# A change to a kernel

A Trainium2 kernel in raw Bass. Each change is traced through the code before it is run; then its result is given, and at the end why.

## The inputs

From the reference program:

~~~python
D_MODEL = 1024
BATCH = 1
SEQ = 256
DEPTH = 1
HEAD_DIM = 64
A_HEADS = 8
DIL_PATTERNS = ((128, 1), (512, 4), (2048, 16))
DIL_BLOCK = 128
B_HEADS = 8
B_KV_HEADS = 2
B_GROUP = B_HEADS // B_KV_HEADS
CMP_LEN = 32
CMP_STRIDE = 16
CMP_HIDDEN = 128
SEL_BLOCK = 64
SEL_TOPN = 16
SEL_Q_CHUNK = 64
CMP_OVERLAP = (1.0, 2.0, 2.0, 2.0, 1.0)
WIN_LEN = 512
WIN_BLOCK = 128
N_BRANCH = 3
REL_BUCKETS = 32
REL_MAX_DIST = 2048
N_HEADS_TOTAL = A_HEADS + B_HEADS
FFN_HIDDEN = ((-(-8 * D_MODEL // 3)) + 255) // 256 * 256
RMS_EPS = 1e-6
A_WIDTH = A_HEADS * HEAD_DIM
B_WIDTH = B_HEADS * HEAD_DIM
KV_WIDTH = B_KV_HEADS * HEAD_DIM
GATE_WIDTH = B_HEADS * N_BRANCH
IN_SPLITS = (A_WIDTH, A_WIDTH, A_WIDTH, B_WIDTH, KV_WIDTH, KV_WIDTH, KV_WIDTH, KV_WIDTH, KV_WIDTH, KV_WIDTH, GATE_WIDTH)
IN_WIDTH = sum(IN_SPLITS)
SCALE = HEAD_DIM ** -0.5
DEPTH_2 = 2
GRID_W = 64
CTX_LEN = 256
ATT_HEADS = 8
ATT_HEAD_DIM = 64
ATT_QK_DIM = ATT_HEADS * 2 * ATT_HEAD_DIM
Q_BLOCK = 128
def setup_inputs(seed=0):
    out = dict(first_inputs(seed))
    for name, value in second_inputs(seed + 1).items():
        if name != "x":
            out[name + "_2"] = value
    return out
def setup_inputs(seed=0):
    import zlib
    import numpy as np
    out = dict(_drawn_inputs(seed))
    spreads = {}
    factors = {'norm1_g': 6.628,
     'rel_bias': 3.438,
     'cmp_k_b1': 8.0,
     'cmp_v_b1': 8.0,
     'norm2_g': 3.781,
     'norm_f_g': 2.703,
     'norm_mix_g_2': 3.022,
     'conv_b_2': 8.0,
     'ssd_d_2': 8.0,
     'ssd_norm_g_2': 5.019,
     'lambda_q1_2': 3.237,
     'lambda_k1_2': 8.0,
     'lambda_q2_2': 6.235,
     'lambda_k2_2': 7.09,
     'attn_subln_g_2': 6.591}
    for name, (base, spread) in spreads.items():
        noise = np.random.default_rng([zlib.crc32(name.encode()), seed]).standard_normal(out[name].shape)
        drawn = base * np.exp(spread * noise) if base else spread * noise
        out[name] = jnp.asarray(drawn.astype(out[name].dtype))
    for name, factor in factors.items():
        out[name] = (out[name] * factor).astype(out[name].dtype)
    return out
~~~

## The kernel

This version passes the check below. Parts that the changes do not touch are left out, as marked.

~~~python
import math
from contextlib import ExitStack
import numpy as np
import concourse.bass as bass
from concourse import mybir
S = 256
T = 512
D = 1024
P = 128
KC = D // P
HD = 64
NEG = -1.0e30
# ... lines 13 to 20 left out
SSD_X = SSD_Z + DI
SSD_B = SSD_X + DI
SSD_C = SSD_B + 1024
# ... lines 24 to 31 stand in the diff
C_END = 1218
PARAM_ROWS = {
    "norm1_g": (0, 0), "norm2_g": (0, 8), "norm_f_g": (0, 16), "mix0": (0, 24), "mix1": (0, 32),
# ... lines 35 to 40 left out
GEMMS = {"wout1": 8, "ffn1": 2 * FC1, "down1": 8}
# ... lines 42 to 44 left out
SEGMENTS = {"wout1": 1, "down1": 2, "wout20": 2, "f20": 2, "wout21": 1, "f21": 0}
ALONE = {"down1": 2, "wout20": 2, "f20": 2, "wout21": 2, "f21": 2}
NORMS = {"wout1": 0, "down1": 1, "wout20": 2, "f20": 3, "wout21": 4, "f21": 5}
MID = {("ffn1", 8): (0, 2), ("down1", 2): (0, 4), ("wout20", 0): (0, 8), ("f10", 2): (1, 0), ("f10", 5): (1, 2),
       ("f10", 6): (1, 4), ("wout21", 0): (1, 8)}
# ... lines 50 to 62 stand in the diff
QUICK = []
QUICK += [("fu", 0, 0)] + [(x, n, 0) for n in range(1, FC1 // 2) for x in ("fg", "fu")]
DOWN = len(QUICK)
QUICK += [("down1", n, b) for n in range(4) for b in range(3)]
MERGE, WOUT, F1, F2, END = [], [], [], [], []
for _l in range(2):
    MERGE.append(len(QUICK))
    QUICK += [(f"{x}{_l}", p, b) for p in range(4) for x in ("ga", "gs", "so", "ao") if p or x in ("so", "ao")
              for b in range(1 + (x == "so"))]
    WOUT.append(len(QUICK))
# ... lines 73 to 79 left out
LAST_BLOCK = {"so0": 1, "so1": 1, "down1": 2, "f20": 3, "f21": 3}
def layer_of(j):
    return int(j >= MERGE[1])
def quick_keys(j):
    ph, n, b = QUICK[j]
    if ph in ("f20", "f21"):
        pair = [(ph, n, 4 * k + b) for k in range(2)]
    elif ph == "down1":
        pair = [(ph, n, 3 * k + b) for k in range(2)]
    elif ph in ("fg", "fu"):
        pair = [("ffn1", n, 2 * k + (ph == "fu")) for k in range(2)]
    elif ph[:2] in ("f1", "wo"):
        pair = [(ph, n // 2, 2 * (n % 2) + k) for k in range(2)]
    else:
        pair = [("merge", layer_of(j), 2 * n + k, ph[:2] + str(b) * (ph[:2] == "so")) for k in range(2)]
    return pair + [(ph + "sums", n, b, k) for k in range(2)]
# ... lines 96 to 102 left out
def quick_banks(g):
    ph, n, _ = next(QUICK[j] for j in range(len(QUICK)) if quick_group(j) == g)
# ... lines 105 to 112 left out
    elif ph in ("down1", "f20"):
# ... lines 114 to 119 left out
def quick_depth(j):
    return 3 if QUICK[j][0] == "down1" and QUICK[j][2] == 2 else 4
def third_at(j):
    return 2 * P if QUICK[j][0] == "f21" else 0
# ... lines 124 to 133 left out
def tokens_of(j):
    ph, n, b = QUICK[j]
    of = {"ga0": "xn0", "gs0": "xn0", "ga1": "xn1", "gs1": "xn1", "fu": "fg"}.get(ph, ph)
    return of, n if ph in ("ga0", "gs0", "so0", "ao0") else 0, b
TOKEN_SUMS = []
# ... lines 139 to 144 stand in the diff
    of, n, b, _ = TOKEN_SUMS[k]
    return any(job[0] == of and job[2] == b for job in TOKEN_SUMS[:k])
# ... lines 147 to 168 left out
WIDE = {"A0v": ((0, 1024, P), (P, 2816, 24)), "C": ((0, 2048, S),), "BQ0": ((0, 1536, S),), "BQ1": ((0, 1792, S),),
        "BS": ((0, 2304, S),), "BV": ((0, 2560, S),)}
MIXER = ["A0q", "A0k"] + list(WIDE) + [f"A{_i}{_t}" for _i in (1, 2, 3) for _t in "qkv"]
def state_parts(l):
    parts = []
    for i, ch in enumerate(YORDER[l]):
        for d, order in enumerate((FWD, BWD)):
            if order.index(ch):
                parts.append((i, d, order.index(ch)))
# ... lines 178 to 211 left out
def weight_tiles(a):
# ... lines 213 to 215 left out
    tiles = []
    def col(key, w, at, n=P, k0=0, k1=KC):
        tiles.append((key, [((0, k1 - k0, 0, n), w[:, k0:k1, at:at + n])]))
    def ada(l, u):
        w = chunked(a["ada_w_2"][l])
        for j in range(4):
            tiles.append((("ada", l, u, j), [(None, w[:, 2 * j:2 * j + 2, 512 * u:512 * u + 512])]))
    def pair(where, at):
        if at in where:
# ... lines 225 to 227 left out
    def beside(ph, step):
        if (ph, step) in BESIDE:
            l, u, j = BESIDE[ph, step]
# ... lines 231 to 238 stand in the diff
        else:
            col(x, w1, int(x[1]) * P + 512 * "qkv".index(x[2]))
    half = [a["w_out"][0][512 + 256 * g:768 + 256 * g, :].rearrange("(c p) n -> p c n", p=64) for g in range(2)]
    for i in range(2):
        for t in range(4):
            at = (4 * i + t) * P
            tiles.append((("wout1", i, t), [((0, 4, 0, P), wo[:, 0:4, at:at + P])] +
                          [((4, 4, 0, P, 64 * g), half[g][:, :, at:at + P]) for g in range(2)]))
    pair(GAP, "wout1")
    for i in range(FC1 // 2):
        for n in range(2):
            for k in range(2):
                col(("ffn1", i, 2 * k + n), wu if n else wg, (2 * i + k) * P)
            if i + n:
                tiles += [(key, []) for key in quick_keys(2 * i + n - 1)[2:]]
# ... lines 254 to 264 stand in the diff
        ao, so, wo2 = chunked(a["w_attn_o_2"][l]), chunked(a["w_ssd_o_2"][l]), chunked(a["w_out_2"][l])
        m1, m2 = chunked(a["w_mlp1_2"][l]), chunked(a["w_mlp2_2"][l])
# ... lines 267 to 275 left out
        source = {"ga": (wi, GATE_A), "gs": (wi, GATE_S), "ao": (ao, 0), "so": (so, 0), "wo": (wo2, 0)}
        for i in range(2):
            for x in ("ga", "gs"):
                col(("merge", l, i, x), wi, source[x][1] + i * P)
        for j in range(MERGE[l], F1[l]):
            ph, n, b = QUICK[j]
            x = ph[:2]
            if j == WOUT[l]:
                for t in range(2):
                    col((ph, 0, t), wo2, t * P)
            for k, key in enumerate(quick_keys(j)):
                if k < 2:
# ... lines 288 to 297 stand in the diff
                col((f"f1{l}", i, t), m1, (4 * i + t) * P)
                beside(f"f1{l}", 4 * i + t)
                if t % 2 and i + t > 1:
                    tiles += [(key, []) for key in quick_keys(F1[l] + 2 * i + t // 2 - 1)[2:]]
        for i in range(4):
            for b in range(4):
                for n in (b, 4 + b):
                    col((f"f2{l}", i, n), m2, P * (2 * i + n // 4), P, 8 * b, 8 * b + 8)
                tiles += [(key, []) for key in quick_keys(F2[l] + 4 * i + b)[2:]]
        pair(GAP, f"f2{l}")
    return tiles
def units_diff(layer):
    return [(h, qt, 0 if qt < 2 else S, T if qt < 2 else S) for h in range(8) for qt in range(2 if layer else 4)]
def build(nc, a, out):
# ... lines 312 to 315 left out
    tiles = weight_tiles(a)
    number, full_at, landed = {}, [], [0] * SLOTS
    for n, (key, parts) in enumerate(tiles):
        number[key] = n
        landed[n % SLOTS] += 16 * len(parts)
        full_at.append(landed[n % SLOTS])
# ... lines 322 to 324 left out
    with ctx:
# ... lines 326 to 331 left out
        W = sb("W", [P, SLOTS, KC, P])
        BIG = sb("BIG", [P, 16384])
        TMP = sb("TMP", [P, 12800])
# ... lines 335 to 374 left out
        yz, attT, mT = carve(BIG, (16, T), (KC, T), (KC, T))
        csb, ec, zs = carve(BIG[:, 8192:], (4, 2, 4, P), (4, 4, P), (2, 2, T))
        hid2, = carve(BIG, (FFC, T))
        (tabs, ssq, xs, xc, _, xcd, cbm, btm, mt, H, ysq) = carve(
# ... lines 379 to 388 left out
        def flat_of(v):
            return v.rearrange("p a b -> p (a b)")
        def quarter(at, of=TMP):
            return of[:, at:at + 4 * S].rearrange("p (c n) -> p c n", c=4)
        def eighth(at, of=TMP):
            return of[:, at:at + 4 * P].rearrange("p (c n) -> p c n", c=4)
        kept7 = [TMP[:, 1536 + 1024 * k:2560 + 1024 * k] for k in range(2)]
        piece_at = lambda k: quarter(512 + 1024 * k)
# ... lines 397 to 406 stand in the diff
                  ("down1", 0): [half_at(9, 1), half_at(10, 0), half_at(10, 1)],
                  ("down1", 1): [half_at(3, 0), half_at(3, 1), half_at(0, 1)],
                  ("down1", 2): [half_at(4, 0), half_at(4, 1), half_at(5, 0)]}
        t_pair = [[piece_at(k) for k in of] for of in ((3, 6, 7), (8, 9, 10))]
        tz = [[piece_at(k) for k in of] for of in ((0, 3, 4), (5, 6, 7), (8, 9, 10), (11, 1))]
        tz[3].append(quarter(6 * T, flat_of(xnT[:, :, :])))
        slot_full = [sem(f"slot_full{s}") for s in range(SLOTS)]
        slot_used = [sem(f"slot_used{s}") for s in range(SLOTS)]
# ... lines 415 to 431 left out
        u_sc, u_mx, u_ex, u_pn, u_tp, u_pt, u_pv, u_out = (
            {k: sem(f"{k}_{x}") for k in ("att",)}
# ... lines 434 to 451 left out
        q_s, q_v, q_t, q_p1, q_p2, q_p7, q_rel = (
            sem(f"quick_{x}") for x in ("weights_summed", "weights_summed_by_vector", "tokens_summed", "first_kept", "second", "seventh", "read"))
        g_before, at = {}, 0
        for ph, n in GEMMS.items():
# ... lines 456 to 466 left out
        def job_of(s):
            return JOBS.index(STEPS[s][0])
# ... lines 469 to 477 left out
        def end(eng):
            eng.drain()
            eng.sem_inc(phase_done, 1)
# ... lines 481 to 484 left out
        def made(eng, key):
            n = number[key]
            eng.wait_ge(slot_used[n % SLOTS], n // SLOTS + 1)
        def slot_of(key):
            return W[:, number[key] % SLOTS, :, :]
        def quick_weights(eng, j):
            *pair, k1, k2 = quick_keys(j)
            for key in pair:
                eng.wait_ge(slot_full[number[key] % SLOTS], full_at[number[key]])
            for key in (k1, k2):
                eng.wait_ge(slot_used[number[key] % SLOTS], number[key] // SLOTS)
            return [slot_of(key) for key in (*pair, k1, k2)]
        def quarters(k):
            of, _, b, j = TOKEN_SUMS[k]
            H, K, l = quick_half(j), quick_depth(j), layer_of(j)
            x = {"so": yz, "ao": attT, "wo": mT1 if l else mT, "f2": hid2, "do": hid1}.get(of[:2], xnT)
            at = 8 * b
            if (of, b) in t_half:
                t = [v[:, 0:K, :] for v in t_half[of, b]]
            elif of in ("f20", "f21"):
                t = tz[b]
            else:
                n = k - sums_job(MERGE[0])
# ... lines 508 to 514 stand in the diff
            if ph[:2] == "so":
                return flat((mT, mT1)[layer_of(j)][:, 2 * n:2 * n + 2, :])
            if ph[:2] == "ao":
# ... lines 518 to 520 left out
            return kept7[{"ga": 0, "gs": 1, "wo": n % 2, "f1": (n + 1) % 2, "f2": 1, "do": 1}[ph[:2]]][:, 0:width]
# ... lines 522 to 525 left out
        def wide_tile(key, n=2):
            s = number[key] % SLOTS
# ... lines 528 to 532 left out
        def scaled_until(ph, c, m=0):
# ... lines 534 to 540 left out
        def _(sp):
            for t in range(2):
                sp.dma_start(xin[:, t, :], a["x"][0, t * P:(t + 1) * P, :]).then_inc(in_x[t], 16)
            for n, (key, parts) in enumerate(tiles):
                s = n % SLOTS
                if n >= SLOTS:
                    sp.wait_ge(slot_used[s], n // SLOTS)
                if key in WIDE and n + 1 >= SLOTS:
                    sp.wait_ge(slot_used[s + 1], (n + 1) // SLOTS)
# ... lines 550 to 567 left out
        def _(pool):
# ... lines 569 to 600 left out
            pool.wait_ge(p_done, ends.index("B23") + 1)
# ... lines 602 to 619 left out
            def weights(j):
                if by_vector(j):
                    return
                wa, wb, w1, w2 = quick_weights(pool, j)
                K = quick_depth(j)
# ... lines 625 to 629 left out
                nc.gpsimd.tensor_tensor(w2[:, 0:K, :], wa[:, K:2 * K, :], w1[:, 4:4 + K, :], ALU.subtract).then_inc(q_s, 1)
# ... lines 631 to 633 left out
            for l in range(2):
# ... lines 635 to 660 left out
                for g in range(NG):
# ... lines 662 to 672 left out
                    for t in range(2):
# ... lines 674 to 678 left out
                        nc.gpsimd.tensor_tensor(ssq[:, 0:nt], (ysq[:, 0, 0:nt] if g == 0 else ssq[:, 0:nt]),
                                                ysq[:, t, 0:nt], ALU.add).then_inc(ssd["acc"], 1)
# ... lines 681 to 684 left out
                for j in range(MERGE[l], END[l] + 1):
                    weights(j)
                    if j == MERGE[0] + 5:
# ... lines 688 to 690 left out
                        pool.wait_ge(n_x, scaled_until("down1", KC - 1, 1))
# ... lines 692 to 697 left out
        def _(act):
# ... lines 699 to 701 left out
            def row_copies(l, u):
                n = 6 * l + u // 2
                columns = T
                if (l, u) in SUMMED:
                    act.wait_ge(ada_rowed, SUMMED.index((l, u)) + 1)
# ... lines 707 to 763 left out
            def keep(x):
                act.wait_ge(p_done, ends.index(x) + 1)
# ... lines 766 to 856 left out
            def first_kept(j):
# ... lines 858 to 862 left out
                if QUICK[j][0] in ("fg", "fu") and QUICK[j][1] >= 2:
                    act.wait_ge(g_free, 4 + g_before["ffn1"] + 4 * (QUICK[j][1] - 1))
                H = quick_half(j)
                copy(kept_at(j)[:, 0:H], PS[quick_banks(quick_group(j))[0]][:, 0:H]).then_inc(q_p1, 1)
# ... lines 867 to 1104 left out
        def _(pe):
            mm = nc.tensor.matmul
            def tile(key):
                n = number[key]
                pe.wait_ge(slot_full[n % SLOTS], full_at[n])
                return W[:, n % SLOTS, :, :]
            def give(last, key):
                last.then_inc(slot_used[number[key] % SLOTS], 1)
# ... lines 1113 to 1167 left out
            def first_sums(ph, m):
                def of():
# ... lines 1170 to 1173 left out
                return of
# ... lines 1175 to 1181 left out
            def gap(ph, m, n):
# ... lines 1183 to 1194 left out
                if ph == "down1":
                    mm(PS[6][:, 0:S], ones, flat(diag1), start=True, stop=True).then_inc(r1_ps, 1)
                ada_rows(l, u + 1, range(2, 4))
            def scaled(ph):
# ... lines 1199 to 1206 stand in the diff
            for t in range(2):
                pe.wait_ge(in_x[t], 16)
# ... lines 1209 to 1222 left out
            def free_bank(x):
                n = ends.index(x)
                if n >= 2:
                    evicted(ends[n - 2])
            def piece(x):
# ... lines 1228 to 1268 left out
                    both = wide_tile("BS", 4).rearrange("p (a k n) -> p k a n", a=2, n=S)[:, :, :, P:S]
# ... lines 1270 to 1312 left out
                if x == end_of:
                    pe.drain()
                    pe.sem_inc(p_done, 1)
            def opened(key):
                pe.wait_ge(slot_full[number[key] % SLOTS], full_at[number[key]])
# ... lines 1318 to 1368 left out
            def values(s):
# ... lines 1370 to 1374 left out
                job = job_of(s)
                out = PS[6 + job % 2]
                if job >= 2:
                    pe.wait_ge(s_job, job - 1)
# ... lines 1379 to 1400 left out
            def first_outputs():
                for n, job in enumerate(JOBS):
                    k = int(job[1]) + 4 * (job[0] == "B")
                    pe.wait_ge(s_job, n + 1)
                    for t in range(4):
# ... lines 1406 to 1409 left out
                        w = W[:, number["wout1", 0, t] % SLOTS, :, :]
# ... lines 1411 to 1414 left out
                        yield
# ... lines 1416 to 1418 left out
            for s in range(len(STEPS) + 2):
# ... lines 1420 to 1424 left out
                for _ in range(EARLY.get(s, (0, 0))[0]):
                    next(early)
                if s >= 2:
                    values(s - 2)
                for _ in range(EARLY.get(s, (0, 0))[1]):
                    next(early)
# ... lines 1431 to 1434 left out
            for _ in early:
                pass
            def quick(j):
                ph, n, b = QUICK[j]
                ka, kb, k1, k2 = quick_keys(j)
                w1, w2, wb = slot_of(k1), slot_of(k2), slot_of(kb)
# ... lines 1441 to 1447 stand in the diff
                    for c in range(K):
                        done = mm(PS[bank][:, third + half * H:third + half * H + H], w[:, at + c, :], x[:, c, :],
                                  start=first and opens and c == 0, stop=last and closes and c == K - 1)
                    return done
# ... lines 1452 to 1467 left out
                if ph == "down1" and n == 0:
                    pe.wait_ge(g_free, 4 + g_before["ffn1"] + 2 * min(8 * b + 8, FC1))
# ... lines 1470 to 1472 left out
                seventh(bank_a, 0, wa, 0, b11, opens=True)
                seventh(bank_a, 1, wa, K, b21, closes=True).then_inc(q_p2, 1)
# ... lines 1475 to 1480 left out
                pe.wait_ge(q_t, sums_before(job) + 2)
                give(seventh(bank_d, 0, w1, 4, t2, opens=True, closes=bank_c != bank_d), ka)
                bank_free(2)
                if g == quick_group(MERGE[l]):
# ... lines 1485 to 1491 stand in the diff
                    first_sums(ph, 2 if l else 4)()
                give(seventh(bank_b, 0, w2, 0, b22, closes=True), k2)
# ... lines 1494 to 1498 left out
            for n in range(2):
                product([("ffn1", 0, 2 * n)], PS[5 + n][:, 0:S], x1, ready=None if n else scaled("wout1"))
            ada_columns(*GAP["wout1"])
            for j in range(MERGE[0]):
                quick(j)
                ph, n, b = QUICK[j]
                if ph == "fu" and ("ffn1", n) in MID:
                    sum_rows(*MID["ffn1", n])
                if quick_last(j) and (ph, n) in MID:
                    sum_rows(*MID[ph, n])
            gap("down1", 4, T)
            for l in range(2):
# ... lines 1511 to 1631 left out
                pe.sem_inc(dt_pe, 1)
# ... lines 1633 to 1747 left out
                        w = tile(("merge", l, i, t))
# ... lines 1749 to 1801 left out
                pe.wait_ge(q_rel, 3 * quick_group(WOUT[l] - 2) + 3)
# ... lines 1803 to 1838 left out
        def _(dve):
# ... lines 1840 to 1843 left out
            def adds(l, u):
# ... lines 1845 to 1853 left out
                V.tensor_tensor(modc[:, l, 4 * u:4 * u + 8, 0:m].rearrange("p (u t) m -> p u t m", u=2), columns,
                                prmT[:, 1, 48 * l + 4 * u:48 * l + 4 * u + 8].rearrange("p (u t) -> p u t", u=2)
                                .unsqueeze(3).to_broadcast([P, 2, 4, m]), ALU.add).then_inc(ada_added, 1)
# ... lines 1857 to 1869 left out
            def sums(ph, step):
                if (ph, step) not in BESIDE:
                    return
                l, u, j = BESIDE[ph, step]
                pair = (l, u - u % 2)
                q, n = SUMMED.index(pair), number["ada", l, u, j]
                if q >= 2 and u == pair[1] and j == 0:
                    dve.wait_ge(ada_kept, 6 * SUMMED[q - 2][0] + SUMMED[q - 2][1] // 2 + 1)
                dve.wait_ge(slot_full[n % SLOTS], full_at[n])
                w = wide_slot(n % SLOTS)
                for k in range(2):
                    if j + k:
                        dve.drain()
                    for m in range(conditions(pair)):
                        dst = asum[:, q % 2, conditions(pair) * (u % 2) + m, :]
                        c = cact[:, 2 * j + k, 2 + m:3 + m]
                        if j + k == 0:
                            last = V.tensor_scalar(dst, w[:, 0, :], c, None, ALU.mult)
                        else:
                            last = V.scalar_tensor_tensor(out=dst, in0=w[:, k, :], scalar=c, in1=dst,
                                                          op0=ALU.mult, op1=ALU.add)
                last.then_inc(slot_used[n % SLOTS], 1)
# ... lines 1892 to 1932 left out
            dve.sem_inc(g_free, 4)
# ... lines 1934 to 1942 left out
            for c in range(KC):
# ... lines 1944 to 1946 left out
                if c == 3:
                    dve.wait_ge(in_line, 48)
                    dve.wait_ge(line_ps, 1)
                    V.tensor_tensor(lines_b, PS[7][0:16, 0:LINE], lines_c, ALU.add).then_inc(line_sb, 1)
            def windows(x):
                g = int(x[1])
                dve.wait_ge(*kept_of("pos"))
                dve.wait_ge(p_done, ends.index(x) + 1)
# ... lines 1955 to 2054 left out
            V.tensor_reduce(small[:, 8:12], lamt[:, :, :], AX.X, ALU.add).then_inc(set_s, 1)
# ... lines 2056 to 2059 left out
            for l in range(2):
                init = 0.8 - 0.6 * math.exp(-0.3 * l)
                V.tensor_scalar(small[:, 20 + l:21 + l], small[:, 16 + l:17 + l], init, None, ALU.subtract)
                V.tensor_scalar(small[:, 24 + l:25 + l], prm(f"subln{l}"), 1.0 - init, None, ALU.mult)
            end(dve)
            def last_key(ph, i, n, t):
                return (ph, i, {"down1": 3 * t + 2, "f20": 4 * t + 3, "f21": 4 * t + 3}.get(ph, t))
            def summed(ph, c, n):
# ... lines 2068 to 2072 left out
                last = V.tensor_tensor(ssum[:, 0:n], xnT[:, 0, 0:n] if c == 1 else ssum[:, 0:n], xnT[:, c, 0:n], ALU.add)
                if c == KC - 1 - ALONE.get(ph, 1):
                    last.then_inc(n_acc, 1)
            def residual(ph, times, n, n_tok, gate, l=0):
                wide_sum = T if ph in ("wout1", "down1") else n_tok
                for i in range(times):
                    for t in range(n):
# ... lines 2080 to 2086 left out
                        for m, lo, hi in segments(n_tok):
                            h = hT[:, span(c, 1), lo:hi]
                            ps = (PS[t // 2][:, (t % 2) * S:(t % 2) * S + S] if early else PS[4 + t][:, lo:hi]).unsqueeze(1)
                            if gate is None:
                                last = V.tensor_tensor(h, ps, h, ALU.add)
                            else:
                                last = V.scalar_tensor_tensor(out=h, in0=ps, scalar=modc[:, l, span(c + gate, 1), m:m + 1]
                                                              .rearrange("p a b -> p (a b)"),
                                                              in1=h, op0=ALU.mult, op1=ALU.add)
# ... lines 2096 to 2098 left out
                            V.tensor_scalar(xnT[:, c, S:T], hT[:, c, 0:S], prm("final", k=c), None, ALU.mult)\
                                .then_inc(n_hg, 1)
                        if t == 0:
# ... lines 2102 to 2116 stand in the diff
                dve.drain()
# ... lines 2118 to 2124 stand in the diff
            def used(j):
                made(dve, quick_keys(j)[3])
            def gained(c, m, part, gate, H, l):
                h = hT[:, c, m * H:m * H + H]
                if gate == UNGATED:
                    return V.tensor_tensor(h, part, h, ALU.add)
                return V.scalar_tensor_tensor(out=h, in0=part, scalar=modc[:, l, gate + c, 0 if l else m:1 if l else m + 1],
                                              in1=h, op0=ALU.mult, op1=ALU.add)
            def combined(j, gate=None):
                g, n, H, at, l = quick_group(j), QUICK[j][1], quick_half(j), third_at(j), layer_of(j)
                bank_a, bank_d, bank_c, bank_b = quick_banks(g)
                whole = kept_at(j)
                c11, both, c22 = whole[:, 0:H], whole[:, H:3 * H], whole[:, 3 * H:4 * H]
# ... lines 2138 to 2140 left out
                if bank_d == bank_c:
                    dve.wait_ge(q_p7, j + 1)
                V.tensor_tensor(c22, c11, PS[bank_d][:, 0:H], ALU.add)
                V.tensor_tensor(c11, c11, PS[bank_a][:, H:2 * H], ALU.add).then_inc(q_rel, 1)
                dve.wait_ge(q_p7, j + 1)
                dve.drain()
                V.tensor_tensor(u4u3, c22.unsqueeze(1).to_broadcast([P, 2, H]),
                                PS[bank_c][:, at:at + 2 * H].rearrange("p (a n) -> p a n", a=2), ALU.add)
                dve.drain()
                V.tensor_tensor(c22, both[:, H:2 * H], PS[bank_c][:, at:at + H], ALU.add).then_inc(q_rel, 1)
                if gate is not None:
                    gained(2 * n, 0, c11, gate, H, l)
                    dve.drain()
                    gained(2 * n + 1, 1, c22, gate, H, l)
                used(j)
                dve.drain()
                V.tensor_tensor(both, both, PS[bank_b][:, 0:2 * H], ALU.add).then_inc(q_rel, 1)
                if gate is not None:
                    dve.drain()
                    gained(2 * n, 1, both[:, 0:H], gate, H, l).then_inc(g_free, 1)
                    gained(2 * n + 1, 0, both[:, H:2 * H], gate, H, l).then_inc(g_free, 1)
            def weights_summed(j):
                if not by_vector(j):
                    return
                wa, wb, w1, w2 = quick_weights(dve, j)
                K = quick_depth(j)
                V.tensor_tensor(w1[:, 0:K, :], wb[:, 0:K, :], wb[:, K:2 * K, :], ALU.add)
                dve.drain()
                V.tensor_tensor(wb[:, 0:K, :], wa[:, 0:K, :], wb[:, 0:K, :], ALU.subtract)
                V.tensor_tensor(w1[:, 4:4 + K, :], w1[:, 0:K, :], wa[:, 0:K, :], ALU.subtract)
                dve.drain()
                V.tensor_tensor(w2[:, 0:K, :], wa[:, K:2 * K, :], w1[:, 4:4 + K, :], ALU.subtract).then_inc(q_v, 1)
# ... lines 2173 to 2176 left out
            sums_of_tokens = tokens_summed(0)
            for _ in range(3):
                next(sums_of_tokens)
            made(dve, ("ffn1", 0, 2))
# ... lines 2181 to 2186 stand in the diff
                sums("ffn1", j)
                combined(j)
                if ph == "fu":
                    dve.wait_ge(g_mid, i + 1)
                    dve.drain()
# ... lines 2192 to 2201 stand in the diff
                ph, n, b = QUICK[j]
                if j + 1 < MERGE[0]:
                    weights_summed(j + 1)
                if b == 0 and n:
# ... lines 2206 to 2213 stand in the diff
            mid = FC1
            for l in range(2):
                nt = wide(l)
# ... lines 2217 to 2220 left out
                def conv(g, t):
# ... lines 2222 to 2225 left out
                    for k in (0, 1, 3, 4):
                        lo, hi = max(0, 2 - k), S - max(0, k - 2)
                        last = V.scalar_tensor_tensor(out=acc[:, :, lo:hi], in0=raw[:, :, lo + k - 2:hi + k - 2],
                                                      scalar=tap(l, g, t, k), in1=acc[:, :, lo:hi],
                                                      op0=ALU.mult, op1=ALU.add)
# ... lines 2231 to 2242 left out
                def carried(g, step):
                    R("states", 3 * g + step + 1)
                    ps = PS[6 + step % 2][:, :].rearrange("p (d c) -> p d c", d=2)
                    if step == 0:
                        V.tensor_copy(H[:, :, 0, :], ps).then_inc(ssd["h"], 1)
                        return
                    for d, chunks in enumerate((FWD, BWD)):
                        V.tensor_tensor(H[:, d, step, :].rearrange("p (h e) -> p h e", e=HD),
                                        H[:, d, step - 1, :].rearrange("p (h e) -> p h e", e=HD),
                                        per_head(3, chunks[step], d, g), ALU.mult)
                    dve.drain()
                    V.tensor_tensor(H[:, :, step, :], H[:, :, step, :], ps, ALU.add).then_inc(ssd["h"], 1)
# ... lines 2255 to 2265 left out
                def rope(h):
# ... lines 2267 to 2277 left out
                    V.tensor_tensor(qk[:, h % 2, :, 0:S], qk[:, h % 2, :, 0:S], qkt[:, :, :], ALU.add).then_inc(roped, 1)
# ... lines 2279 to 2315 left out
                V.tensor_tensor(tabs[:, 1, :, :], PS[3][:, 0:256].rearrange("p (c h) -> p c h", c=4), tabs[:, 2, :, :],
                                ALU.subtract).then_inc(dt_dve, 1)
# ... lines 2318 to 2320 left out
                for g in range(NG):
# ... lines 2322 to 2365 left out
                    for t in range(2):
                        R("ychunk", n_ch * (g + 1))
                        y = yz[:, 2 * g + t, 0:nt]
                        V.tensor_tensor(y, y, PS[2 + t][:, 0:nt], ALU.add)
                    dve.drain()
                    for t in range(2):
                        y = yz[:, 2 * g + t, 0:nt]
                        V.tensor_tensor(y, y, zs[:, g % 2, t, 0:nt], ALU.mult).then_inc(ssd["y1"], 1)
                dve.wait_ge(cs_out, 16 * (l + 1))
                name = f"att{l}"
# ... lines 2376 to 2382 stand in the diff
                    V.tensor_scalar(otm[:, qt, h, :], PS[7][:, qt * P:(qt + 1) * P], cola[:, s % 4, 4:5], None, ALU.mult)\
                        .then_inc(u_out["att"], 1)
                for s, (h, qt, k0, nk) in enumerate(us):
# ... lines 2386 to 2397 left out
                    V.scalar_tensor_tensor(out=Pa[:, s % 2, 0, 0:nk], in0=Pa[:, s % 2, 1, 0:nk], scalar=c[:, 6:7],
                                           in1=Pa[:, s % 2, 0, 0:nk], op0=ALU.mult, op1=ALU.add).then_inc(u_pn["att"], 1)
                    if s == 0:
                        dve.wait_ge(ssd_sum, l + 1)
                        V.tensor_scalar(ssq[:, 0:nt], PS[6][:, 0:nt], 1.0 / DI, EPS, ALU.mult, ALU.add).then_inc(ssd_ms, 1)
                    if h < 7 and qt == nq - 1 and l == 1:
# ... lines 2404 to 2410 stand in the diff
                V.tensor_scalar(oss[:, 0:nq, :], oss[:, 0:nq, :], 1.0 / P, EPS, ALU.mult, ALU.add).then_inc(o_ms, 1)
                dve.wait_ge(o_rt, l + 1)
# ... lines 2413 to 2421 left out
                                        PS[2 * (qt % 2) + half][:, :].rearrange("p (h q) -> p h q", h=4),
                                        small[:, 24 + l:25 + l], None, ALU.mult).then_inc(o_kept, 1)
# ... lines 2424 to 2442 stand in the diff
                    if quick_last(j):
                        combined(j)
                    if ph[:2] == "so" and b == 1:
# ... lines 2446 to 2451 left out
                    if ph[:2] == "ao":
# ... lines 2453 to 2455 left out
                        V.tensor_tensor(pair, pair, kept_at(j), ALU.add).then_inc(m_free, 2)
                k = sums_job(WOUT[l])
                dve.drain()
                last_sums_of_wout = tokens_summed(k)
                for _ in range(3):
                    next(last_sums_of_wout)
# ... lines 2462 to 2464 left out
                for t in range(2):
                    made(dve, (wout, 0, t))
                    if t:
                        for _ in last_sums_of_wout:
# ... lines 2469 to 2472 left out
                for j in range(WOUT[l], F1[l]):
# ... lines 2474 to 2496 left out
                for j in range(first1, final + 1):
# ... lines 2498 to 2500 left out
                    if ph == f1:
                        sums(f1, 2 * n)
                        sums(f1, 2 * n + 1)
                        if n % 2 == 0:
                            between(f1, n // 2 - 1)
                    if ph == f1 and n in (13, 15):
                        dve.wait_ge(g_free, 4 + g_before[f1] + 4 * (n - 11))
                        all_summed(k + (n - 13) // 2)
                    if ph == f2 and n == 0 and b < 2:
                        used(first2 - 1)
                        dve.wait_ge(g_free, 4 + g_before[f1] + 8 * (b + 3))
                        all_summed(k + 2 + b)
# ... lines 2513 to 2536 left out
    "attn_subln_g_2", "w_attn_o_2", "w_ssd_o_2", "w_out_2", "norm_mlp_g_2", "w_mlp1_2", "w_mlp2_2", "final_norm_g_2",
]
# ... lines 2539 to 2545 stand in the diff
        aps[name] = nc.dram_tensor(f"in_{name}", value.shape, mybir.dt.from_np(value.dtype), kind="ExternalInput").ap()
    out = nc.dram_tensor("out_0", (1, S, D), mybir.dt.float32, kind="ExternalOutput").ap()
# ... lines 2548 to 2550 left out
~~~

## The check

Each version is built for the chip and then run in the instruction-level simulator with its race detector on. The run must end, and the outputs must be finite and agree with the reference within bounds. A version can fail by a data race, a semaphore race, a deadlock, NaN or inf, wrong values, a read of memory that it has not written, or a refusal by the build. The simulator fills memory that was never written with NaN and refuses most reads of bytes that still belong to an earlier tile.

## Change 1, to the kernel above

~~~diff
--- before.py
+++ after.py
@@ -24,8 +24,7 @@
 SSD_DT = SSD_C + 1024
 GATE_A = SSD_DT + 64
 GATE_S = GATE_A + D
-SLOTS = 12
-SKIPPED = "skipped"
+SLOTS = 14
 LINE = 383
 C_ID, C_UP, C_LO, C_ONE, C_PERM = 0, 128, 256, 384, 512
 C_COS, C_SIN, C_CMP, C_SEL, C_STK = 640, 896, 1152, 1182, 1186
@@ -50,13 +49,18 @@
 def parts_of(pair):
     return [(pair[0], pair[1] + k, j) for k in range(2) for j in range(4)]
 BESIDE = {}
-for _ph, _steps, _parts in (("ffn1", range(1, 17, 2), parts_of((0, 2))), ("ffn1", (17, 19, 21), parts_of((0, 4))[:3]),
-                            ("down1", range(5), parts_of((0, 4))[3:]), ("merge0", range(8), parts_of((0, 8))),
+for _ph, _steps, _parts in (("ffn1", range(1, 17, 2), parts_of((0, 2))), ("ffn1", (17,), parts_of((0, 4))[:1]),
+                            ("down1", range(7), parts_of((0, 4))[1:]), ("merge0", range(8), parts_of((0, 8))),
                             ("f10", range(24), parts_of((1, 0)) + parts_of((1, 2)) + parts_of((1, 4))),
                             ("merge1", range(8), parts_of((1, 8)))):
     for _s, _part in zip(_steps, _parts):
         BESIDE[_ph, _s] = _part
 SUMMED = sorted(MID.values())
+def merge_step(l, ph, n, b):
+    x = ph[:2]
+    if l == 0:
+        return 2 * n + (x == "ao") if x == "ao" or x == "so" and b == 0 else None
+    return 3 * (n - 1) + ("ga", "so", "ao").index(x) if n and x in ("ga", "so", "ao") and b == 0 else None
 def conditions(pair):
     return 1 if pair[0] == 1 and pair[1] >= 4 else 2
 GAP = {"wout1": (0, 0), "down1": (0, 6), "wout20": (0, 10), "f20": (1, 6), "wout21": (1, 10)}
@@ -139,6 +143,8 @@
 for _j in range(len(QUICK)):
     if tokens_of(_j) not in [_job[:3] for _job in TOKEN_SUMS]:
         TOKEN_SUMS.append((*tokens_of(_j), _j))
+_at = [_job[0] for _job in TOKEN_SUMS].index("ao1")
+TOKEN_SUMS[_at:_at + 2] = TOKEN_SUMS[_at + 1], TOKEN_SUMS[_at]
 def sums_job(j):
     return [job[:3] for job in TOKEN_SUMS].index(tokens_of(j))
 def sums_again(k):
@@ -231,8 +237,6 @@
             w = chunked(a["ada_w_2"][l])
             tiles.append((("ada", l, u, j), [(None, w[:, 2 * j:2 * j + 2, 512 * u:512 * u + 512])]))
     for x in MIXER:
-        if x == "BS":
-            tiles += [((SKIPPED, k), []) for k in range(2)]
         if x in WIDE:
             tiles.append((x, [(("wide", at, n), w1[:, :, col0:col0 + n]) for at, col0, n in WIDE[x]]))
             tiles.append((x + "+", []))
@@ -254,11 +258,10 @@
             beside("ffn1", 2 * i + n)
     for i in range(4):
         for b in range(3):
+            beside("down1", 3 * i + b)
             for k in (b, 3 + b):
                 col(("down1", i, k), wd, P * (2 * i + k // 3), P, 8 * b, min(8 * b + 8, FC1))
             tiles += [(key, []) for key in quick_keys(DOWN + 3 * i + b)[2:]]
-            if b:
-                beside("down1", 2 * i + b - 1)
     pair(GAP, "down1")
     for l in range(2):
         wi = chunked(a["w_in_2"][l])
@@ -288,10 +291,7 @@
                     col(key, source[x][0], source[x][1] + (2 * n + k) * P, P, 8 * b, 8 * b + 8)
                 else:
                     tiles.append((key, []))
-            if x == "so" and b == 0:
-                beside(f"merge{l}", 2 * n)
-            if x == "ao":
-                beside(f"merge{l}", 2 * n + 1)
+            beside(f"merge{l}", merge_step(l, ph, n, b))
         pair(GAP, f"wout2{l}")
         for i in range(8):
             for t in range(4):
@@ -397,10 +397,10 @@
         half_at = lambda k, h: eighth(512 + 1024 * k + 512 * h)
         mT1, = carve(flat_of(mT), (KC, S))
         t_first = [quarter(1024 * k, flat_of(mT)) for k in (1, 2, 3)]
-        t_half = {("so1", 0): [eighth(2048 + 512 * k, flat_of(mT)) for k in range(3)],
-                  ("so1", 1): [half_at(6, 1), half_at(7, 0), half_at(7, 1)],
+        beside_yz = [yz[:, 4 * i:4 * i + 4, S + P * m:S + P * m + P] for i in range(4) for m in range(2)]
+        t_half = {("so1", 0): beside_yz[0:3], ("so1", 1): beside_yz[3:6],
                   ("ao1", 0): [half_at(k, 1) for k in (8, 9, 10)],
-                  ("xn1", 0): [half_at(3, 0), half_at(3, 1), half_at(6, 0)],
+                  ("xn1", 0): beside_yz[6:8] + [eighth(2048, flat_of(mT))],
                   ("wout21", 0): [half_at(k, 0) for k in (8, 9, 10)],
                   ("f11", 0): [half_at(k, 0) for k in (8, 9, 10)],
                   ("fg", 0): [half_at(8, 0), half_at(8, 1), half_at(9, 0)],
@@ -508,7 +508,8 @@
                 t = t_pair[1] if of == "f10" else t_pair[(n - 1) % 2] if n else t_first
             if of == "f21":
                 t = [v.rearrange("p c n -> p (c n)")[:, 0:4 * H].rearrange("p (c n) -> p c n", c=4) for v in t]
-            return (*(x[:, at + K * i:at + K * i + K, H * m:H * m + H] for i in range(2) for m in range(2)), *t)
+            b11, x12, b21, b22 = (x[:, at + K * i:at + K * i + K, H * m:H * m + H] for i in range(2) for m in range(2))
+            return b11, x12, b21, b22, *t, eighth(2560, flat_of(mT)) if of == "xn1" else x12
         def kept_at(j):
             ph, n, _ = QUICK[j]
             width = 4 * quick_half(j)
@@ -1199,8 +1200,6 @@
                 return lambda k: pe.wait_ge(n_x, scaled_until(ph, k))
             def shifted(ph):
                 return lambda k: pe.wait_ge(n_sh, 8 * (NORMS[ph] - 1) + k + 1)
-            for k in range(2):
-                pe.sem_inc(slot_used[number[SKIPPED, k] % SLOTS], 1)
             pe.wait_ge(in_id, 16)
             pe.wait_ge(in_n1, 16)
             nc.tensor.transpose(PS[6][:, 0:8], rows[0:8, 0, :], ident[0:8, 0:8]).then_inc(g1_t, 1)
@@ -1441,7 +1440,7 @@
                 g, first, last = quick_group(j), quick_first(j), quick_last(j)
                 bank_a, bank_d, bank_c, bank_b = quick_banks(g)
                 job = sums_job(j)
-                b11, b12, b21, b22, t1, t2, t4 = quarters(job)
+                b11, _, b21, b22, t1, t2, t4, t3 = quarters(job)
                 H, K, l = quick_half(j), quick_depth(j), layer_of(j)
                 f1 = f"f1{l}"
                 def seventh(bank, half, w, at, x, opens=False, closes=False, third=0):
@@ -1485,7 +1484,7 @@
                     pe.wait_ge(m_sig, 16 * l + 4)
                 give(seventh(bank_c, 0, w1, 0, t1, opens=bank_c != bank_d, third=third_at(j)), k1)
                 pe.wait_ge(q_t, sums_before(job + 1))
-                seventh(bank_c, 1, wb, 0, b12, closes=True, third=third_at(j)).then_inc(q_p7, 1)
+                seventh(bank_c, 1, wb, 0, t3, closes=True, third=third_at(j)).then_inc(q_p7, 1)
                 bank_free(3)
                 give(seventh(bank_b, 1, wb, K, t4, opens=True), kb)
                 if j in (F1[l] - 1, END[l], MERGE[0] - 1):
@@ -2102,15 +2101,15 @@
                             between(ph, i - 1)
                         sums(ph, c)
             def tokens_summed(k):
-                b11, b12, b21, b22, t1, t2, t4 = quarters(k)
+                b11, x12, b21, b22, t1, t2, t4, t3 = quarters(k)
                 if sums_again(k):
-                    V.tensor_tensor(t2, b12, b11, ALU.add).then_inc(q_t, 1)
+                    V.tensor_tensor(t2, x12, b11, ALU.add).then_inc(q_t, 1)
                     dve.drain()
                     V.tensor_tensor(t1, b22, t2, ALU.subtract).then_inc(q_t, 1)
                     yield
                     V.tensor_tensor(t4, b21, t2, ALU.subtract).then_inc(q_t, 1)
                     return
-                V.tensor_tensor(t1, b12, b11, ALU.subtract).then_inc(q_t, 1)
+                V.tensor_tensor(t1, x12, b11, ALU.subtract).then_inc(q_t, 1)
                 dve.drain()
                 yield
                 V.tensor_tensor(t2, b22, t1, ALU.subtract).then_inc(q_t, 1)
@@ -2118,7 +2117,7 @@
                 yield
                 V.tensor_tensor(t4, b21, t2, ALU.subtract).then_inc(q_t, 1)
                 yield
-                V.tensor_tensor(b12, b22, b12, ALU.subtract).then_inc(q_t, 1)
+                V.tensor_tensor(t3, b22, x12, ALU.subtract).then_inc(q_t, 1)
             def all_summed(k):
                 for _ in tokens_summed(k):
                     pass
@@ -2181,6 +2180,12 @@
             for _ in sums_of_tokens:
                 pass
             adds(*GAP["wout1"])
+            def down_sums():
+                for k in (1, 2):
+                    dve.drain()
+                    yield from tokens_summed(k)
+                    yield
+            sums_of_hidden = down_sums()
             for j in range(DOWN):
                 ph, i, _ = QUICK[j]
                 weights_summed(j + 1)
@@ -2192,10 +2197,8 @@
                     gates = kept7[i % 2][:, 0:2 * S]
                     V.tensor_tensor(flat(hid1[:, 2 * i:2 * i + 2, :]), gates, kept_at(j), ALU.mult).then_inc(g_free, 4)
                     between("ffn1", i - 1)
-                    if i in (8, 9):
-                        dve.drain()
-                        all_summed(i - 7)
-            sums("ffn1", DOWN)
+                    for _ in range((i >= 4) + (i == 10)):
+                        next(sums_of_hidden)
             dve.drain()
             all_summed(3)
             for j in range(DOWN, MERGE[0]):
@@ -2206,8 +2209,7 @@
                     summed(ph, 2 * n - 2, T)
                     summed(ph, 2 * n - 1, T)
                     between(ph, n - 1)
-                if b:
-                    sums(ph, 2 * n + b - 1)
+                sums(ph, j - DOWN)
                 if quick_last(j):
                     combined(j, UNGATED)
             normed("down1", T, lambda c, m: acol[:, 0, c, m:m + 1])
@@ -2376,7 +2378,12 @@
                 nq = nt // P
                 us = units[name]
                 job0 = sums_job(MERGE[l])
-                first_token_sums = tokens_summed(job0)
+                early_jobs = [job0] + [job0 + 1, job0 + 2] * l
+                def early_sums():
+                    for k in early_jobs:
+                        yield from tokens_summed(k)
+                        yield
+                first_token_sums = early_sums()
                 def out_of(s):
                     h, qt = us[s][0:2]
                     dve.wait_ge(u_pv["att"], 32 * l + s + 1)
@@ -2404,7 +2411,7 @@
                         rope(h + 1)
                     if s:
                         out_of(s - 1)
-                    if (10 if l else 20) <= s < (14 if l else 24):
+                    if (4 if l else 20) <= s < (16 if l else 24):
                         next(first_token_sums, None)
                 out_of(len(us) - 1)
                 dve.wait_ge(o_sq, 32 * l + len(us))
@@ -2424,19 +2431,18 @@
                 dve.wait_ge(ssd_rt, l + 1)
                 V.reciprocal(ssq[:, 0:nt], ssq[:, 0:nt])
                 dve.drain()
-                for k in (1, 2):
-                    all_summed(job0 + k)
-                sums(f"merge{l}", 0)
+                for k in (job0 + 3,) if l else (job0 + 1, job0 + 2):
+                    all_summed(k)
+                if l == 0:
+                    sums("merge0", 0)
                 weights_summed(MERGE[l])
                 for j in range(MERGE[l], WOUT[l]):
                     ph, p, b = QUICK[j]
                     pair = flat((mT, mT1)[l][:, 2 * p:2 * p + 2, :])
-                    if ph[:2] == "so" and b == 0 and p:
-                        sums(f"merge{l}", 2 * p)
-                    if ph[:2] == "ao":
-                        sums(f"merge{l}", 2 * p + 1)
+                    if l or p or ph[:2] == "ao":
+                        sums(f"merge{l}", merge_step(l, ph, p, b))
                     k = sums_job(j) + 1
-                    if k >= job0 + 3 and TOKEN_SUMS[k][3] == j + 1 < WOUT[l]:
+                    if l == 0 and k >= job0 + 3 and TOKEN_SUMS[k][3] == j + 1 < WOUT[l]:
                         used(TOKEN_SUMS[k - 1][3] - 1)
                         all_summed(k)
                     weights_summed(j + 1)
@@ -2539,7 +2545,7 @@
 def kernel(**inputs):
     import concourse.bacc as bacc
     from concourse.bass_utils import run_bass_kernel_spmd
-    nc = bacc.Bacc("TRN2", target_bir_lowering=False, num_devices=1)
+    nc = bacc.Bacc("TRN2", target_bir_lowering=False, num_devices=1, dynamic_dma_scratch_size=8192)
     arrays, aps = {}, {}
     for name, value in [(n, np.ascontiguousarray(inputs[n])) for n in NAMES] + list(constants().items()):
         arrays[f"in_{name}"] = value
~~~

### Trace

1. Hunks in order.
- `SLOTS` 12 to 14, `SKIPPED` gone: `W`, `slot_full`, `slot_used`, every `number[...] % SLOTS`.
- `BESIDE`: ffn1 keeps 17 of 17/19/21; down1 becomes `range(7)` with `parts_of((0, 4))[1:]`. New `merge_step`.
- `TOKEN_SUMS`: ao1 exchanged with its successor.
- MIXER loses the two empty tiles before BS.
- Tile order: the down1 side tile precedes its step's weights; merge side tiles go by `merge_step`.
- `t_half`: so1 and xn1 move to `beside_yz` and mT.
- `quarters` returns eight values with `t3`; PE `quick` and DVE `tokens_summed` follow; PE's two skipped increments go.
- DVE: `down_sums` spread over ffn1; sums calls moved; layer 1's early sums cover three jobs.
- `dynamic_dma_scratch_size=8192`.

2. Space. A slot is KC*P*4 = 8*128*4 = 4096 bytes per partition, so two add 8192. The Trainium skill (SBUF) puts the DMA-descriptor scratch at 16 KiB per partition; 8192 instead gives back 8192. Net growth is 0 bytes. The visible weight loads come from `sp`, which generates descriptors in hardware and needs no SBUF ring. Four semaphores are added (two per list); their total is in left-out lines.

3. Do wide tiles stay contiguous? MIXER numbering, starting at 0 on the printed lines: A0q 0, A0k 1, A0v 2-3, C 4-5, BQ0 6-7, BQ1 8-9, BS 10-11, BV 12-13. `wide_tile("BS", 4)` needs four adjacent slots: 10..13 out of 14, no wrap. Formerly the two skipped tiles moved BS to 12, slot 0. The removed `sem_inc` on `slot_used[number[SKIPPED, k] % SLOTS]` belonged to tiles that no longer exist, so each slot's count is again one use per tile.

4. Side tiles, ffn1 and down1. FC1 = 22, so DOWN = 1 + 2*10 = 21. ffn1 steps 1..15 odd carry (0,2), step 17 the first part of (0,4), down1 steps 0..6 the other seven: eight in all. DVE calls `sums("ffn1", j)` for j 0..20, which reaches 17; the dropped `sums("ffn1", DOWN)` was step 21, now empty. `sums(ph, j - DOWN)` visits 0..11. PE's `sum_rows(0, 4)` follows down1 n=2, whose last step is 8, after step 6.

5. Can the down1 order deadlock? With the side tile of step j at n0: wa, wb, k1, k2 at n0+1..n0+4, the next side tile n0+5, the next weights n0+6..n0+9. Even while n0 is still held, n0+9 is within 14 and does not need slot n0. It replaces n0-5, the side tile of j-1, already summed by DVE. n0+8 replaces n0-6, k2 of j-2, which PE frees; PE at j-2 needs banks released by `combined` of earlier groups and token sums, all issued earlier on DVE. No cycle. At the entry, side tile 0 is summed at j=21 and the tiles of 21 come just behind it: same distances.

6. Merge steps. Layer 0: so/b=0 gives 2n and ao gives 2n+1, as before; step 0 is summed before the loop and `if l or p or ph[:2] == "ao"` excludes a repeat. Layer 1: n=1 ga 0, so 1, ao 2; n=2 gives 3, 4, 5; n=3 gives 6, 7, and 8, which is not in BESIDE. gs and so/b=1 give None, and both `beside` and `sums` ignore a key not in BESIDE. "wo" keys also give None. DVE sums step j at the start of j and its tile follows k2 of j, before j+1's weights: the consumer order equals the tile order.

7. Spread hidden sums. nexts: i=4..9 one each, i=10 two, total 8. `down_sums` yields three times in each `tokens_summed` plus once: 4+4 = 8. Job 1 reads hid1 chunks 0..7, written by i=3; its first read is at i=4 behind a drain. Job 2 reads 8..15, written by i=7; first read at i=8, again behind a drain. Job 3 (16..21) follows i=10 and `dve.drain()`. The in-place x12 write happens at i=7 and i=10, and hid1 is read by PE only in down1, which waits on `q_t`.

8. Is the TMP region of job 1 free four steps of `i` earlier? It is half_at(9,1), (10,0), (10,1): 10240..11776. kept7 covers 1536..3584 and the fg sums 8704..10240. No overlap among printed ffn1 buffers; the left-out carves are not visible, so this is not fully closed. Job 2's 3584..4608 and 1024..1536 also miss kept7.

9. The swap. Layer 1 QUICK begins so1 b0, so1 b1, ao1, then ga1 (job xn1), so the list becomes so1/0, so1/1, xn1, ao1. DVE issues job0..job0+2 during attention, then `all_summed(job0 + 3)`, ao1, where attT was consumed before too. q_t therefore counts in list order; PE's waits for ao1 lie above those for xn1, so its later ga1 wait is already met. Layer 0 has `[job0] + [...] * 0` and still sums job0+1 and job0+2. The in-loop sum is now `l == 0` only, and layer 1 has no other merge job.

10. Trip count in attention, layer 1: 8 heads x 2 = 16 units; s = 4..15 gives 12 nexts; three jobs take 4 each. so1/0 at 4..7, so1/1 at 8..11, xn1 at 12..15. The t3 statement runs on each fourth next.

11. Are early operands final? yz: DVE's own `y * zs` completes for all groups before the attention loop, and at s=0 DVE waits `ssd_sum`, behind the squares. Any later write of yz by another engine would sit in left-out lines; none is printed. xnT: PE still needs it for later heads, and the old form overwrote b12. For xn1 `t3` is `eighth(2560, flat_of(mT))`, so xnT is only read. PE uses `t3` in `seventh(bank_c, 1, wb, 0, t3, ...)`, gated by `sums_before(job + 1)`, which includes the fourth increment.

12. New scratch bytes. yz is (16, T), and layer 1 uses columns 0:256 (`y = yz[:, ..., 0:nt]`). beside_yz takes columns 256..511: eight disjoint [P, 4, 128] views, so1/0 three, so1/1 three, xn1 two. Layer 0 keeps yz at full width through attention, so the shared attention buffers cannot lie there. Layer 0's hid2 reads of those bytes ended before DVE took the f20 results. hid2 in layer 1 comes after the merge products. mT 2048..3072 is BIG 14336..15360, the first half of zs, whose last reader is DVE's own multiply; mT1 ends at 2048. so1's old mT sums are gone, so no sharing.

13. Hazards inside `tokens_summed`: t1, drain, t2, drain, t4, t3. The yields separate issue but the drains remain between producer and reader. The dropped `used(...)` guarded layer 1's in-loop sum, which is gone; layer 0 keeps its own. All operands are SBUF fp32 on DVE; in layer 1's merge jobs they are [P, 4, 128] on each side.

14. Weighing. No step reached a fault. The riskiest new access is xn1's early sum while PE still reads xnT, closed by `eighth(2560, flat_of(mT)) if of == "xn1" else x12`. What remains open includes aliasing of TMP 10240..11776 and any later write of yz in left-out lines, and the semaphore total. The forecast is that the version passes.

Verdict before the run: it passes the check (chance of passing: 80 in 100).

### Result

The version passed the check. It also gave the right result on a Trainium2 chip.

## Why change 1 passed

A near version failed with a data race:

~~~text
RaceCondition: Single-core race (core 0)
READ(TMP) without proper synchronization with prior op WRITE(TMP) which is DVE instruction #2296, but this READ is only synchronized with DVE instructions through #2293.
Prior Instruction I-20804 : DVE TensorTensor out=[dt.float32@TMP_set+10240:[[12800, 128], [1, 512]]] in=[dt.float32@BIG_set+10368:[[16384, 128], [512, 4], [1, 128]], dt.float32@TMP_set+9216:[[12800, 128], [1, 512]]] op=AluOpType.subtract  update:S[quick_tokens_summed]++1
[cut]
~~~

From that version to this one:

~~~diff
--- before.py
+++ after.py
@@ -144,4 +144,6 @@
     if tokens_of(_j) not in [_job[:3] for _job in TOKEN_SUMS]:
         TOKEN_SUMS.append((*tokens_of(_j), _j))
+_at = [_job[0] for _job in TOKEN_SUMS].index("ao1")
+TOKEN_SUMS[_at:_at + 2] = TOKEN_SUMS[_at + 1], TOKEN_SUMS[_at]
 def sums_job(j):
     return [job[:3] for job in TOKEN_SUMS].index(tokens_of(j))
@@ -2377,5 +2379,5 @@
                 us = units[name]
                 job0 = sums_job(MERGE[l])
-                early_jobs = [job0] + [job0 + 1, job0 + 3] * l
+                early_jobs = [job0] + [job0 + 1, job0 + 2] * l
                 def early_sums():
                     for k in early_jobs:
@@ -2430,7 +2432,6 @@
                 V.reciprocal(ssq[:, 0:nt], ssq[:, 0:nt])
                 dve.drain()
-                for k in (job0 + 1, job0 + 2):
-                    if k not in early_jobs:
-                        all_summed(k)
+                for k in (job0 + 3,) if l else (job0 + 1, job0 + 2):
+                    all_summed(k)
                 if l == 0:
                     sums("merge0", 0)
~~~

The place that could most easily break is the order of increments on `q_t`. It is one running count: PE waits for `sums_before(job) + 2`, so DVE must finish the token-sum jobs in `TOKEN_SUMS` order. That rule comes from the code.

In the near version the list ran so1 b0, so1 b1, ao1, xn1, but DVE issued `[job0] + [job0 + 1, job0 + 3]` early and ao1 (job0+2) last. Each of these four jobs increments four times. Counting from c before job0, ao1's wait is c+10 (reading `sums_before`, whose body is left out, as the sum of earlier jobs). xn1's increments are c+9 to c+12, while ao1's t2 arrives at c+14.

The message fits. TMP+10240 is `half_at(9, 1)`, ao1's t2; TMP+9216 is its t1; BIG+10368 is attT chunk 4, column 128, its b22. The READ's engine is not printed; likely it is PE's `seventh(bank_d, 0, w1, 4, t2, ...)`, ordered only through #2293 where #2296 was needed.

Here `TOKEN_SUMS[_at:_at + 2] = TOKEN_SUMS[_at + 1], TOKEN_SUMS[_at]` puts xn1 at job0+2 and ao1 at job0+3, `early_jobs` takes job0+2, and `for k in (job0 + 3,) if l` ends with ao1. The wait becomes c+14, met by ao1's own t2.

The trace in hindsight. Step 9 decided it: "q_t therefore counts in list order" is exactly what the near version lacked. Step 14 ranked xn1's early sum as the riskiest access; step 9's point was the one that broke nearby. Left-out lines or guesses carried part of step 2 (semaphore total), step 8 (TMP 10240..11776), step 9 (the body of `sums_before`), step 11 (later writers of yz), step 12 (other buffers over yz) and step 13 (what `used` guarded). The passing check settles the build's space, and shows no race or wrong value from that aliasing in the simulator; the chip run gave the right result.

To carry over. When a change issues jobs early and one shared counting semaphore serves them all, compare the producer's issue order with the order from which the waits' counts are computed, job by job.
